# A change to a kernel

A Trainium2 kernel in raw Bass. Each change is traced through the code before it is run; then its result is given, and at the end why.

## The inputs

From the reference program:

~~~python
D_MODEL = 1024
BATCH = 1
SEQ = 256
DEPTH = 2
DEC_BATCH = 8
DEC_SEQ = 1
PAST_LEN = 2048
PAGE_SIZE = 128
MIX_DIM = 2 * D_MODEL
RWKV_DIM = MIX_DIM // 2
RWKV_HEAD = 64
RWKV_HEADS = RWKV_DIM // RWKV_HEAD
DECAY_LORA = 64
AAA_LORA = 64
GATE_LORA = 160
RWKV_PROJ = 3 * RWKV_DIM + DECAY_LORA + AAA_LORA + GATE_LORA
RWKV_GN_EPS = 64e-5
SC_DIM = MIX_DIM // 4
SC_WIDTH = 3
SC_PROJ = 3 * SC_DIM
SSM_DIM = MIX_DIM // 4
SSM_HEADDIM = 64
SSM_HEADS = SSM_DIM // SSM_HEADDIM
SSM_GROUPS = 2
SSM_STATE = 128
SSM_CONV = 4
SSM_CONV_DIM = SSM_DIM + 2 * SSM_GROUPS * SSM_STATE
SSM_PROJ = SSM_DIM + SSM_CONV_DIM + SSM_HEADS
SSD_CHUNK = 128
IN_COLS = RWKV_PROJ + SC_PROJ + SSM_PROJ
D_FF = 2816
NORM_EPS = 1e-6
kernel_name = 'hymba_rwkv7_shortconv_mamba2_macaron_step'
~~~

The reference program's inputs, by name, type and shape:

~~~text
x_prompt: float32 [1, 256, 1024]
x_sample: float32 [8, 1, 1024]
state_rwkv_shift: float32 [2, 8, 3360]
state_rwkv_wkv: float32 [2, 8, 16, 64, 64]
state_sc_buf: float32 [2, 8, 2, 512]
state_ssm_conv: float32 [2, 8, 3, 1024]
state_ssm: float32 [2, 8, 8, 64, 128]
norm_ffn1: float32 [2, 1024]
ffn1_w_in: float32 [2, 1024, 5632]
ffn1_w_out: float32 [2, 2816, 1024]
norm_mix: float32 [2, 1024]
w_in: float32 [2, 1024, 6440]
rwkv_mu: float32 [2, 3360]
rwkv_w0: float32 [2, 1024]
rwkv_w2: float32 [2, 64, 1024]
rwkv_a0: float32 [2, 1024]
rwkv_a2: float32 [2, 64, 1024]
rwkv_g2: float32 [2, 160, 1024]
rwkv_k_k: float32 [2, 1024]
rwkv_k_a: float32 [2, 1024]
rwkv_r_k: float32 [2, 16, 64]
rwkv_ln_w: float32 [2, 1024]
rwkv_ln_b: float32 [2, 1024]
sc_conv_w: float32 [2, 3, 512]
sc_norm: float32 [2, 512]
ssm_conv_w: float32 [2, 4, 1024]
ssm_conv_b: float32 [2, 1024]
ssm_dt_bias: float32 [2, 8]
ssm_A_log: float32 [2, 8]
ssm_D: float32 [2, 8]
ssm_norm: float32 [2, 512]
w_out: float32 [2, 2048, 1024]
norm_ffn2: float32 [2, 1024]
ffn2_w_in: float32 [2, 1024, 5632]
ffn2_w_out: float32 [2, 2816, 1024]
norm_final: float32 [1024]
~~~

## The kernel

This version passes the check below. Parts that the changes do not touch are left out, as marked.

~~~python
from contextlib import ExitStack
import numpy as np
import concourse.bass as bass
from concourse import mybir
F32 = mybir.dt.float32
F32R = mybir.dt.float32r
ALU = mybir.AluOpType
ACT = mybir.ActivationFunctionType
AX = mybir.AxisListType
P = 128
D = 1024
T = 256
NS = 8
N = T + NS
# ... lines 15 to 18 left out
HS = 64
RT = 8
RWKV_PROJ = 3 * D + 64 + 64 + 160
XT = 27
SC = 512
ST = SC // P
# ... lines 25 to 29 left out
NCH = T // C
# ... lines 31 to 35 left out
ROWS_A = (("norm_mix", 8), ("norm_ffn2", 8), ("rwkv_mu", 27), ("rwkv_w0", 8), ("rwkv_a0", 8),
          ("rwkv_k_k", 8), ("rwkv_k_a", 8), ("rwkv_r_k", 8), ("rwkv_ln_w", 8), ("rwkv_ln_b", 8))
# ... lines 38 to 45 left out
def shape_constants():
    i = np.arange(P)
    same = (i[:, None] // C) == (i[None, :] // C)
    parts = {}
# ... lines 50 to 55 stand in the diff
    def level_t(b):
        return (k // (2 * b) == j // (2 * b)) & (k % (2 * b) >= b) & (j % (2 * b) < b)
    parts["first"] = level_t(1) * 1.0
    parts["levels"] = np.concatenate([level_t(b) for b in LEVELS], 1) * 1.0
    t = np.arange(T)
    parts["neg"] = np.concatenate([np.where(t[None, :] >= i[:, None], 0.0, -1e30),
                                   np.where(i[None, :] >= i[:, None], 0.0, -1e30)], 1)
    parts["scan"] = np.tile((np.arange(C + 1) > 0) * 1.0, NCH)[None, :].repeat(P, 0)
    at, where = 0, {}
    for name, a in parts.items():
# ... lines 66 to 73 left out
class Part:
# ... lines 75 to 80 left out
    def finish(self):
        while self.slot is not None:
            self.slot = next(self.program, None)
# ... lines 84 to 92 left out
    def s(self, name):
        if name not in self.named:
            self.named[name] = self.sem(name)
        return self.named[name]
# ... lines 97 to 109 left out
class Stream:
# ... lines 111 to 147 left out
    def split_hi(self, act, n):
        if n >= len(self.halves):
            return
        p, _, w, k = self.halves[n]
        if p >= len(self.resident):
            act.wait_ge(self.loaded[(p - len(self.resident)) % self.raw_ring], self.landed[p])
        if n >= self.RING:
            act.wait_ge(self.used, n - self.RING + 1)
        act.activation(self.hi[n % self.RING][:, 0:k, 0:w], self._raw(n), ACT.Copy).then_inc(self.hi_ready, 1)
# ... lines 157 to 191 left out
class Env:
    def const(self, name):
        at, n = CONST_WHERE[name]
        return self.cst[:, at:at + n]
    def col(self, name, i=0, n=1):
        return self.cols[:, COL[name] + i:COL[name] + i + n]
class Norm(Follower):
    def __init__(self, st, env, tag, gain, bank, h_hi, h_lo, rs, sq, rt, x_ready=None):
        self.env, self.gain, self.bank, self.x_ready = env, gain, bank, x_ready
# ... lines 201 to 213 left out
    def act_square(self, act):
        if self.x_ready is not None:
            act.wait_ge(self.x_ready, KT)
        act.activation(self.sq[:], self.env.x[:], ACT.Square).then_inc(self.squared, 1)
    def dve_fold(self, dve):
        dve.wait_ge(self.squared, 1)
        for i, w in enumerate((4, 2, 1)):
            if i:
                dve.wait_ge(self.folded, i)
            dve.tensor_tensor(self.sq[:, 0:w], self.sq[:, 0:w], self.sq[:, w:2 * w], ALU.add).then_inc(self.folded, 1)
    def pe_mean(self, pe):
        pe.wait_ge(self.folded, 3)
        pe.matmul(self.env.ps[:, self.bank, 0:N], self.env.const("mean"), self.sq[:, 0], start=True, stop=True).then_inc(self.summed, 1)
# ... lines 227 to 238 left out
    def __init__(self, st, env, layer, x_ready=None):
        self.env, self.layer, self.x_ready = env, layer, x_ready
# ... lines 241 to 282 left out
class Ffn:
    def __init__(self, st, env, tag, ws, base, norm, place, bank_free, following=None, side=None, mean_after=1, h_made=False):
        self.env, self.ws, self.base, self.norm, self.bank_free = env, ws, base, norm, bank_free
# ... lines 286 to 300 left out
        ws, base, buf = self.ws, self.base, self.buf
# ... lines 302 to 329 left out
    def dve(self, dve):
        ws, base, buf, env, rs = self.ws, self.base, self.buf, self.env, self.norm.rs
# ... lines 332 to 361 left out
        for mt in range(KT):
# ... lines 363 to 372 left out
            dve.scalar_tensor_tensor(out=env.x[:, mt], in0=pr[:, mt % 2], scalar=0.5, in1=env.x[:, mt],
                                     op0=ALU.mult, op1=ALU.add).then_inc(self.x_added, 1)
# ... lines 375 to 389 left out
        ws, base, env, norm = self.ws, self.base, self.env, self.norm
# ... lines 391 to 419 left out
        self.env = env
# ... lines 421 to 456 left out
        env, ps = self.env, self.env.ps
# ... lines 458 to 472 left out
        env, ps = self.env, self.env.ps
# ... lines 474 to 548 left out
        self.env, self.d, self.x_ready = env, d, x_ready
# ... lines 550 to 554 left out
        env = self.env
# ... lines 556 to 561 left out
        env = self.env
# ... lines 563 to 569 left out
        env, ident = self.env, self.env.const("ident")
# ... lines 571 to 575 left out
        env, ident = self.env, self.env.const("ident")
# ... lines 577 to 596 left out
        env = self.env
# ... lines 598 to 605 left out
        env = self.env
# ... lines 607 to 614 left out
        env, y = self.env, self.d["y_prompt"][0].rearrange("(a p) f -> a p f", p=P)
# ... lines 616 to 643 left out
def front_stage(nc, env, mix, layer, d):
    with Stage(nc, f"front{layer}") as st:
        s, ps, at = st.s, env.ps, mix.place
        ident, mean, head = env.const("ident"), env.const("mean"), env.const("head")
# ... lines 648 to 665 left out
        ws = Stream(st, KT, pieces, halves, raw_ring=3, resident=env.first_raw, made=(env.first_hi, env.first_lo), on_dve={*range(0, base, 2), *range(1, len(halves), 2),
                                                                    *range(base + 4, base + 14, 2), *range(base + 26, base + 43, 2),
                                                                    *range(base + 48, base + H, 2)})
        order = [m for kind, m in tiles if kind in ("rwkv", "tail")]
# ... lines 670 to 708 left out
        with nc.Block() as block:
# ... lines 710 to 928 left out
            def _(dve):
# ... lines 930 to 976 left out
                def side(dve):
# ... lines 978 to 1010 left out
                    for c in range(2):
                        dve.tensor_tensor(xdt[:, c], ps[:, B + c, :].rearrange("p (h e) -> p h e", h=8),
                                          tok[:, 2 + c].unsqueeze(2).to_broadcast([P, 8, HS]), ALU.mult).then_inc(s("xdt_done"), 1)
                    for j in range(4):
                        yield 14 + 2 * j
                        for h in (2 * j, 2 * j + 1):
# ... lines 1017 to 1020 left out
                            dve.scalar_tensor_tensor(out=seg[:, h % 2, 0:T], in0=ps[:, A, c0:c0 + T], scalar=tok[:, 0, h:h + 1],
                                                     in1=neg[:, 0:T], op0=ALU.subtract, op1=ALU.add).then_inc(s("seg_done"), 1)
                            dve.scalar_tensor_tensor(out=seg[:, h % 2, T:384], in0=ps[:, A, c0 + P:c0 + T], scalar=tok[:, 1, h:h + 1],
                                                     in1=neg[:, T:384], op0=ALU.subtract, op1=ALU.add).then_inc(s("seg_done"), 1)
# ... lines 1025 to 1039 left out
                    for m in range(4):
                        dve.scalar_tensor_tensor(out=ym[:, m, 0:T], in0=xa[:, m, 0:T], scalar=env.dcol[:, m:m + 1],
                                                 in1=ps[:, B + m // 2, (m % 2) * T:(m % 2) * T + T], op0=ALU.mult,
                                                 op1=ALU.add).then_inc(s("y_done"), 1)
# ... lines 1044 to 1049 left out
                    for i in range(4):
# ... lines 1051 to 1055 left out
                        dve.wait_ge(s("u_done"), ST)
                        done = conv_prompt(dve, s("uconv"), acc[:, i, 0:T], u[:, i], lambda j: env.col("sc_conv_w", 4 * j + i), 3, done)
                    for m in range(4):
                        yield 28 + 2 * m + m // 2
                        if m == 3:
                            dve.wait_ge(s("sc_ms"), 1)
                            dve.tensor_scalar(sc_root[:], ps[:, EB, 0:N], D / SC, NORM_EPS, ALU.mult, ALU.add).then_inc(s("sc_read"), 1)
# ... lines 1063 to 1096 left out
                    for g in range(2):
                        dve.wait_ge(s("ssm_ms"), g + 1)
                        dve.tensor_scalar(root[:, g], ps[:, B + g, 0:N], D / 256, NORM_EPS, ALU.mult, ALU.add).then_inc(s("ssm_read"), 1)
                    def cumulate(p):
# ... lines 1101 to 1104 left out
                        dve.tensor_tensor_scan(mix.cum[:, p].rearrange("p c t -> p (c t)"), env.const("scan"),
                                               mix.cum[:, p].rearrange("p c t -> p (c t)"), 0.0, ALU.mult,
                                               ALU.add).then_inc(s("cum_sum"), 1)
# ... lines 1108 to 1178 left out
            def _(pe):
# ... lines 1180 to 1185 left out
                def side(pe):
# ... lines 1187 to 1286 left out
                    for slot in range(39, 51):
# ... lines 1288 to 1301 left out
                        if slot < 43:
                            for p in (2 * slot - 78, 2 * slot - 77):
# ... lines 1304 to 1308 left out
                                pe.matmul(ps[:, B + p % 2, 0:N], head, nrm[:, p], start=True, stop=True).then_inc(s("norm_ps"), 1)
                        for p in {44: (0, 1), 46: (2, 3), 49: (4, 5), 50: (6, 7)}.get(slot, ()):
# ... lines 1311 to 1315 left out
                            pe.matmul(ps[:, B + p % 2, 0:N], head, rk[:, p % 2], start=True, stop=True).then_inc(s("bonus_ps"), 1)
# ... lines 1317 to 1334 left out
    mix = Mix()
    with ExitStack() as ctx:
        aligned = lambda a: (a + 31) // 32 * 32
        xs_at, ys_at, mix.xs, mix.ys = env.xs_at, env.ys_at, env.xs, env.ys
        def rounded(name, address, first):
            return nc.alloc_sbuf_tensor_at(f"{name}_{layer}", [P, RT, N], F32R, offset=address + 4 * N * first)
        mix.short_hi, mix.short_lo = rounded("short_hi", xs_at, 8), rounded("short_lo", ys_at, 0)
        mix.y_hi, mix.y_lo = rounded("y_hi", xs_at, 16), rounded("y_lo", xs_at, 0)
# ... lines 1343 to 1360 left out
def back_stage(nc, env, mix, layer, d):
    LV, V = len(LEVELS), 5
    KK, DEC, MB, KEY, REC = range(V)
    with Stage(nc, f"back{layer}") as st:
        s, ps, at = st.s, env.ps, mix.place
# ... lines 1366 to 1368 left out
        pq = st.sb("decays", [P, 2, 2, NCH, C + 1])
# ... lines 1370 to 1391 left out
        rows = st.sb("sample_rows", [P, V, NS, HS])
        prod, outer = st.sb("prod", [P, NS, HS]), st.sb("outer", [P, 2, NS, HS])
        sav = st.sb("sample_sa", [P, NS])
        state, fin = st.sb("sample_wkv", [P, 2, NS, HS]), st.sb("final_state", [C, 2, P])
        r, k, v = mix.xs[:, 0:8], mix.xs[:, 8:16], mix.xs[:, 16:24]
        ident, cau, eye2 = env.const("ident"), env.const("cau2"), env.const("eye2")
        first, levels = env.const("first"), env.const("levels")
# ... lines 1399 to 1401 left out
        fout = d["p_wkv"][layer, 0].rearrange("(m h) i j -> m i h j", h=2)
        STEPS = 8
# ... lines 1404 to 1416 stand in the diff
            return sum(1 for (pair, j), n in copied.items() if j and n <= copied[p, i])
        def load_row(e, m, n):
            for h in range(2):
                e.dma_start(rows[half[h], n].rearrange("p b j -> p (b j)"),
# ... lines 1421 to 1427 stand in the diff
            for c in range(KT // 2):
                halves += [(len(pieces), off * P, P, KT) for off in range(2)]
# ... lines 1430 to 1433 left out
        ws = Stream(st, KT, pieces, halves, raw_ring=3, on_dve={*range(1, len(halves), 2), *range(OUT_HALVES + 4, len(halves), 2)}, buffers=(
            [at(f"out_raw{i}", o, [P, KT, 2 * P]) for i, o in enumerate((12288, 37760, 29184))],
            [at(f"out_hi{i}", o, [P, KT, P], F32R) for i, o in enumerate((0, 4096, 8192, 20736))],
            [at(f"out_lo{i}", o, [P, KT, P], F32R) for i, o in enumerate((24832, 63104, 67200, 71296))]))
# ... lines 1438 to 1448 left out
        with nc.Block() as block:
            @block.sync
            def _(sp):
# ... lines 1452 to 1454 left out
                for n in range(V):
                    sp.dma_start(row_mem[n].rearrange("f b j -> b f j"),
                                 flat[n * NS:(n + 1) * NS, 0:D].rearrange("b (f j) -> b f j", j=HS)).then_inc(s("scratch"), 16)
# ... lines 1458 to 1462 left out
                for m in range(RT):
# ... lines 1464 to 1467 left out
                    for n, used in ((KK, 1), (DEC, 3), (MB, 4), (KEY, 0), (REC, 7)):
                        if n == KEY:
                            sp.wait_ge(s("key_row_used"), m + 1)
                        else:
                            sp.wait_ge(s("step"), STEPS * m + used)
                        if m + 1 < RT:
                            load_row(sp, m + 1, n)
                        if n == KEY:
                            sp.wait_ge(s("step"), STEPS * m + 6)
# ... lines 1477 to 1489 left out
            def _(pool):
# ... lines 1491 to 1504 left out
                def level(p, i):
                    n = order_of[p, i]
                    if n >= 2:
                        pool.wait_ge(s("t1_ps"), n - 1)
                    pool.tensor_tensor(lev[:, n % 2], gm[:, p % 3, :, 0],
                                       levels[:, i * C:(i + 1) * C].unsqueeze(1).to_broadcast([P, 4, C]),
                                       ALU.mult).then_inc(s("lev_done"), 1)
                def key_row(m):
                    pool.wait_ge(s(f"row{KEY}_in"), 32 * (m + 1))
                    if m:
                        pool.wait_ge(s("step"), STEPS * (m - 1) + 6)
                    pool.tensor_tensor(outer[:, 1], rows[:, KEY], v[:, m, T:N].unsqueeze(2).to_broadcast([P, NS, HS]),
                                       ALU.mult).then_inc(s("key_row_used"), 1)
                def short_split_lo(q):
                    pool.wait_ge(s("short_hi"), q + 1)
                    c = slice(2 * q, 2 * q + 2)
                    pool.tensor_tensor(short_lo[:, c], mix.ys[:, c], short_hi[:, c].bitcast(F32), ALU.subtract).then_inc(s("short_lo"), 1)
                for g in range(RT + 1):
                    b = g - 1
                    if g < RT:
                        pool.wait_ge(s("masked"), 2 * g + 2)
                        if g >= 3:
# ... lines 1527 to 1553 stand in the diff
                ffn.pool(pool)
            @block.scalar
            def _(act):
                def decays(p):
                    if p >= 3:
                        act.wait_ge(s("weighed"), 4 * (p - 2))
                    for i, sign in enumerate((-DECAY, DECAY)):
                        act.activation(pq[:, p % 2, i], mix.cum[:, p], ACT.Exp, scale=sign).then_inc(s("pq_done"), 1)
                def tokens(p, part):
                    act.wait_ge(s("tok_ps"), 2 * p + part + 1)
                    if part == 0:
                        act.activation(tok[:, p % 3, 0:2].rearrange("p a c f -> p (a c f)"), ps[:, GB, :], ACT.Copy).then_inc(s("tok_in"), 1)
                    else:
                        act.activation(tok[:, p % 3, 2].rearrange("p c f -> p (c f)"), ps[:, GB + 1, 0:T], ACT.Copy).then_inc(s("tok_in"), 1)
                        act.activation(rw[:, p % 2, :, 1].rearrange("p (h c) f -> p h c f", h=2),
                                       ps[:, GB + 1, T:2 * T].rearrange("p (c h f) -> p h c f", c=2, h=2), ACT.Copy).then_inc(s("tok_in"), 1)
                def t1_copy(p, i):
                    n = order_of[p, i]
                    act.wait_ge(s("t1_ps"), n + 1)
                    if n >= 2:
                        act.wait_ge(s("u_ps"), n - 1)
                    act.activation(t1[:, n % 2].rearrange("p q t -> p (q t)"), ps[:, T1B, 0:4 * C], ACT.Copy).then_inc(s("t1_in"), 1)
                def x_copy(p, i):
                    if i:
                        act.wait_ge(s("u_ps"), order_of[p, i - 1] + 1)
                    else:
                        act.wait_ge(s("x_ps"), p + 1)
                    act.activation(x[:, p % 2].rearrange("p q t -> p (q t)"), ps[:, XB + p % 2, 0:4 * C], ACT.Copy).then_inc(s("x_in"), 1)
                def rv_copy(p):
                    act.wait_ge(s("rv_ps"), p + 1)
                    act.activation(rw[:, p % 2, :, 0], ps[:, WB, 0:4 * C].rearrange("p (q f) -> p q f", q=4), ACT.Copy).then_inc(s("rv_in"), 1)
                def uw_copy(p):
                    act.wait_ge(s("uw_ps"), p + 1)
                    act.activation(uw[:].rearrange("p q a f -> p (q a f)"), ps[:, WB, :], ACT.Copy).then_inc(s("uw_in"), 1)
                def state_copy(p, c):
                    n = 4 * p + c
                    act.wait_ge(s("st_ps"), n + 1)
                    act.activation(state_at[:, c], ps[:, EB + c % 2, G0 + c // 2 * C:G0 + c // 2 * C + C], ACT.Copy,
                                   scale=cend[:, p, c:c + 1]).then_inc(s("st_in"), 1)
# ... lines 1593 to 1603 left out
                def short_split_hi(q):
                    c = slice(2 * q, 2 * q + 2)
                    if q == 0:
                        act.wait_ge(s("weighed"), 4 * (RT - 1))
# ... lines 1608 to 1617 stand in the diff
                def inverse_roots(first_pair, end, batch):
                    c = slice(first_pair, end)
# ... lines 1620 to 1624 left out
                def shift_rows(i):
                    w = min(4, XT - 4 * i) * P
                    act.wait_ge(s("shift_ps"), i + 1)
                    if i >= 4:
                        act.wait_ge(s(f"shift_stored{i % 4}"), 32)
                    act.activation(sh_rows[:, i % 4, 0:w], ps[0:9, SHIFT_BANK[i], 0:w], ACT.Copy).then_inc(s("shift_rows_done"), 1)
                def shift_store(i):
                    c = slice(512 * i, min(512 * i + 512, RWKV_PROJ))
                    w = c.stop - c.start
                    act.wait_ge(s("shift_rows_done"), i + 1)
                    act.dma_start(d["p_shift"][layer][0:1, c], sh_rows[0:1, i % 4, 0:w]).then_inc(s(f"shift_stored{i % 4}"), 16)
                    act.dma_start(d["s_shift"][layer][:, c], sh_rows[1:9, i % 4, 0:w]).then_inc(s(f"shift_stored{i % 4}"), 16)
# ... lines 1637 to 1641 left out
                act.wait_ge(s("cend"), 1)
                for g in range(RT + 2):
# ... lines 1644 to 1721 stand in the diff
                    if g == 1:
                        shift_rows(6)
                        shift_store(5)
                        shift_store(6)
                    if c >= 0:
                        state_copy(c, 3)
                        y_copy(c)
                    if g == RT - 1:
                        for i in range(4):
                            act.wait_ge(s(f"shift_stored{i}"), 32 if i == 3 else 64)
                        ws.split_hi(act, 0)
                        ws.split_hi(act, 1)
# ... lines 1734 to 1741 left out
                act.activation(v[:, EARLY:RT - 1], v[:, EARLY:RT - 1], ACT.Ln, bias=env.eps[:, 1:2], scale=1.0 / HS).then_inc(s("var_ln"), 1)
                final_copy(RT - 1)
                act.wait_ge(s("var_ps"), RT)
                act.activation(v[:, RT - 1], ps[:, WB, 0:N], ACT.Ln, bias=env.eps[:, 1:2], scale=1.0 / HS).then_inc(s("var_ln"), 1)
# ... lines 1746 to 1760 left out
            def _(dve):
                def mask(p, h):
                    dve.wait_ge(s("g_ps"), p + 1)
                    dve.tensor_tensor(gm[:, p % 3, 2 * h:2 * h + 2].rearrange("p c (a k) t -> p (c a) (k t)", a=2),
                                      ps[:, GB + h, :].rearrange("p (a t) -> p a t", a=4),
                                      cau[:].unsqueeze(1).to_broadcast([P, 4, 2 * C]), ALU.mult).then_inc(s("masked"), 1)
                def start(p):
                    dve.wait_ge(s("first_done"), p + 1)
                    dve.tensor_tensor(xt[:, p % 3], xt[:, p % 3], eye2.unsqueeze(1).to_broadcast([P, 4, C]),
                                      ALU.add).then_inc(s("start"), 1)
                def turn_blocks(p, i):
                    flat = lambda a: a.rearrange("p q t -> p (q t)")
                    dve.wait_ge(s("x_in"), copied[p, i])
                    dve.transpose(flat(xt[:, p % 3]), flat(x[:, p % 2])).then_inc(s("xt_in"), 1)
                def finish(p):
                    dve.wait_ge(s("u_ps"), order_of[p, 4] + 1)
                    dve.tensor_tensor(xt[:, p % 3], xt[:, p % 3], ps[:, XB + p % 2, 4 * C:8 * C].rearrange("p (q t) -> p q t", q=4),
                                      ALU.add).then_inc(s("xt_up"), 1)
                def transfer(p):
                    by_chunk = lambda a: a.rearrange("p (c o) t -> p o c t", o=2)
                    banks = lambda c0: ps[:, EB:EB + 2, c0:c0 + P].rearrange("p o (c t) -> p o c t", c=2)
                    dve.wait_ge(s("transfer_ps"), p + 1)
                    dve.tensor_tensor(by_chunk(carry[:]), banks(M0), eye2.unsqueeze(1).unsqueeze(1).to_broadcast([P, 2, 2, C]),
                                      ALU.add).then_inc(s("transfer_in"), 1)
                    dve.tensor_tensor(by_chunk(read[:]), banks(R0), by_chunk(a_r(p)[:, 1].rearrange("p (c t) -> p c t", t=C)),
                                      ALU.add).then_inc(s("transfer_in"), 1)
                wide = lambda a: a.unsqueeze(2).to_broadcast([P, NS, HS])
                def step(m, i):
                    st0, n = state[:, m % 2], STEPS * m + i
                    if n:
                        dve.wait_ge(s("step"), n)
# ... lines 1792 to 1803 left out
                    elif i == 4:
                        op = dve.tensor_tensor(st0, st0, outer[:, 0], ALU.add)
                    elif i == 5:
                        dve.wait_ge(s("key_row_used"), m + 1)
                        op = dve.tensor_tensor(st0, st0, outer[:, 1], ALU.add)
                    elif i == 6:
                        dve.wait_ge(s(f"row{REC}_in"), 32 * (m + 1))
                        op = dve.tensor_tensor(prod[:], st0, rows[:, REC], ALU.mult)
# ... lines 1812 to 1832 stand in the diff
                    dve.tensor_tensor(y_lo[:, p], r[:, p], y_hi[:, p].bitcast(F32), ALU.subtract).then_inc(s("y_lo"), 1)
                mask(0, 0)
# ... lines 1835 to 1880 stand in the diff
                        ws.split_lo(dve, 1)
# ... lines 1882 to 1885 left out
                for p in range(2, EARLY):
# ... lines 1887 to 1893 stand in the diff
                ws.split_lo(dve, 7)
# ... lines 1895 to 1899 left out
                for mt in range(KT):
# ... lines 1901 to 1905 left out
                    dve.tensor_tensor(env.x[:, mt], ps[:, OUT_BANK[mt], 0:N], env.x[:, mt], ALU.add).then_inc(s("x_added"), 1)
# ... lines 1907 to 1914 left out
            def _(pe):
                def turn(p, part):
                    pe.wait_ge(s("masked"), 2 * p + 1 + part)
                    src = [b_k(p)[:, 0], b_k(p)[:, 1]] if part == 0 else [v[:, p], a_r(p)[:, 0]]
                    for i, x0 in enumerate(src):
                        for cp in range(2):
                            at = (2 * i + cp) * P
                            mm = pe.transpose(ps[:, GB + part, at:at + P], x0[:, cp * P:(cp + 1) * P], ident)
                    mm.then_inc(s("tok_ps"), 1)
# ... lines 1924 to 1943 left out
                def turn_x(p):
                    pe.wait_ge(s("start"), p + 1)
                    if p == 0:
                        pe.wait_ge(s("turned"), 2)
                    elif p >= 2:
                        pe.wait_ge(s("xt_up"), p - 1)
                    for q in range(4):
                        for w in half:
                            mm = pe.matmul(ps[w, XB + p % 2, q * C:(q + 1) * C], xt[w, p % 3, q], eye2[w], start=q == 0, stop=False,
                                           skip_group_check=True)
                    mm.then_inc(s("x_ps"), 1)
                def level_t1(p, i):
                    n = order_of[p, i]
                    pe.wait_ge(s("lev_done"), n + 1)
                    pe.wait_ge(s("x_in"), copied[p, i])
                    if n:
                        pe.wait_ge(s("t1_in"), n)
                    blocks(T1B, 0, lev[:, n % 2], x[:, p % 2]).then_inc(s("t1_ps"), 1)
                def level_u(p, i):
                    n = order_of[p, i]
                    pe.wait_ge(s("t1_in"), n + 1)
                    if i:
                        pe.wait_ge(s("xt_in"), turned_blocks(p, i))
                    if i < LV - 1:
                        blocks(XB + p % 2, 0, xt[:, p % 3], t1[:, n % 2], False, i == LV - 2).then_inc(s("u_ps"), 1)
                    else:
                        blocks(XB + p % 2, 4 * C, t1[:, n % 2], xt[:, p % 3]).then_inc(s("u_ps"), 1)
                def gv(p):
                    if p == 0:
                        pe.wait_ge(s("shift_rows_done"), 1)
                    pe.wait_ge(s("masked"), 2 * p + 2)
                    pe.wait_ge(s("tok_in"), 3 * p + 2)
                    if p:
                        pe.wait_ge(s("uw_in"), p)
                    if p >= 2:
                        pe.wait_ge(s("var_in"), p - 1)
                    for q in range(4):
                        for w in half:
                            mm = pe.matmul(ps[w, WB, q * C:(q + 1) * C], gm[w, p % 3, q, 2], tok[w, p % 3, 2, q % 2, half[q // 2]],
                                           start=True, stop=True)
                    mm.then_inc(s("rv_ps"), 1)
                def solve(p):
                    pe.wait_ge(s("xt_up"), p + 1)
                    pe.wait_ge(s("rv_in"), p + 1)
                    pe.wait_ge(s("tok_in"), 3 * p + 3)
                    for q in range(4):
                        for w in half:
                            mm = pe.matmul(ps[w, WB, q * P:(q + 1) * P], xt[w, p % 3, q],
                                           rw[w, p % 2, q].rearrange("p a f -> p (a f)"), start=True, stop=True)
                    mm.then_inc(s("uw_ps"), 1)
# ... lines 1994 to 1998 left out
                def transfer(p):
# ... lines 2000 to 2048 left out
                def mean_of(p):
                    pe.wait_ge(s("y_in"), p + 1)
                    pe.wait_ge(s("step"), STEPS * (p + 1))
# ... lines 2052 to 2060 stand in the diff
                        pe.wait_ge(s("short_hi"), 4)
                        pe.wait_ge(s("short_lo"), 4)
# ... lines 2063 to 2087 left out
                for g in range(RT + 2):
                    b, c, p = g - 1, g - 2, g - 3
                    if 0 <= b < RT:
                        level_t1(b, 2)
# ... lines 2092 to 2159 stand in the diff
                variance_of(RT - 1)
                turn_final(RT - 1)
                short(6)
                short(7)
# ... lines 2164 to 2181 left out
        env = Env()
        env.cst = sb("cst", [P, sum(n for _, n in CONST_WHERE.values())])
        env.x = sb("x", [P, KT, N])
        env.eps = sb("eps", [P, 3])
        env.cols = sb("cols", [P, NCOLS])
        env.omu = sb("one_minus_mu", [P, XT])
        env.oka = sb("one_minus_ka", [P, RT])
        env.shift = sb("shift_state", [P, XT, NS])
        env.scb = sb("sc_state", [P, ST, 2 * NS])
        env.conv = sb("conv_state", [P, 8, 3 * NS])
        env.heads = sb("ssm_heads", [8, 5])
        env.dcol = sb("ssm_d", [P, 4])
        env.gains = sb("gains", [P, (DEPTH + 1) * KT])
        env.ps = ctx.enter_context(nc.psum_tensor("ps", [P, 8, 512], F32))
        env.xs_at = (nc.sbuf_base + 31) // 32 * 32
        env.xs = sb("xs", [P, XT, N])
        env.ys_at = (nc.sbuf_base + 31) // 32 * 32
        env.ys = sb("y_short", [P, MT - RT, N])
        carried = lambda name, at, cols, dt: nc.alloc_sbuf_tensor_at(name, [P, KT, cols], dt, offset=at)
        env.in_hi, env.in_lo = carried("in_h_hi", env.xs_at, N, F32R), carried("in_h_lo", env.xs_at + 4 * KT * N, N, F32R)
        env.first_hi = nc.alloc_sbuf_tensor_at("first_hi", [P, KT, P], F32R, offset=(nc.sbuf_base + 31) // 32 * 32 + ZONE + 72960)
        env.first_lo = carried("first_lo", env.xs_at + 8 * KT * N + 1056, 2 * P, F32R)
        env.fin_x, env.fin_sq = carried("fin_x", env.xs_at, N, F32), carried("fin_squares", env.xs_at + 4 * KT * N, N, F32)
        flat = lambda name, at, shape: nc.alloc_sbuf_tensor_at(name, shape, F32, offset=at)
        env.fin_sum = flat("fin_squares_sum", env.xs_at + 8 * KT * N, [P, N])
        env.fin_rows, env.fin_sample_rows = flat("fin_rows", env.xs_at + 8 * KT * N + 1056, [P, 2, D]), flat("fin_sample_rows", env.ys_at, [NS, D])
        env.fin_rs, env.fin_rt = flat("fin_rs", env.ys_at + 4 * D, [P, 4]), flat("fin_root", env.ys_at + 4 * D + 32, [P, 4])
        env.first_raw = [carried("first_raw0", env.xs_at + 8 * KT * N + 1056, 2 * P, F32), carried("first_raw1", env.ys_at, 2 * P, F32)]
# ... lines 2210 to 2230 left out
~~~

## The check

Each version is built for the chip and then run in the instruction-level simulator with its race detector on. The run must end, and the outputs must be finite and agree with the reference within bounds. A version can fail by a data race, a semaphore race, a deadlock, NaN or inf, wrong values, a read of memory that it has not written, or a refusal by the build. The simulator fills memory that was never written with NaN and refuses most reads of bytes that still belong to an earlier tile. The race detector takes semaphore waits and drains, with what follows from them, as order. Queue order serves between TensorE's matmuls and transposes, except in the row-tile case below; on another engine it does not order a compute instruction's write after an earlier compute instruction's read, whatever the distance. It also counts as data races, when nothing orders them, two engines on one PSUM bank and 32-partition quadrant, reads included; two matmuls from different row tiles of one tiling mode into one bank and quadrant; and two Pool instructions in which different Q7 cores both read or both write the same 16 partitions, the cores being counted from each operand's start partition. A wait on an engine's compute instruction covers its earlier compute instructions. Most reads of SBUF or PSUM bytes last written under another tensor's name are refused, padding included.

## Change 1, to the kernel above

~~~diff
--- before.py
+++ after.py
@@ -50,6 +50,7 @@
     parts["ident"] = np.eye(P)
     parts["mean"] = np.full((P, P), 1.0 / D)
     parts["head"] = same * 1.0
+    parts["centre"] = np.eye(P) - same / HS
     j, k = i[:, None] % C, np.arange(C)[None, :]
     parts["cau2"] = np.concatenate([j < k, j <= k], 1) * 1.0
     parts["eye2"] = (j == k) * 1.0
@@ -1404,13 +1405,13 @@
         M0, R0, G0, Y0 = 0, P, 2 * P, 3 * P
         order_of = {}
         for g in range(RT + 1):
-            order = [(g - 1, 2), (g, 0), (g - 1, 3), (g, 1), (g - 1, 4)]
+            order = [(g - 1, 2), (g - 1, 3), (g, 0), (g - 1, 4), (g, 1)]
             for pair, i in order:
                 if 0 <= pair < RT:
                     order_of[pair, i] = len(order_of)
         copied = {}
         for g in range(RT + 1):
-            for pair, i in [(g, 0), (g - 1, 3), (g, 1), (g - 1, 4), (g, 2)]:
+            for pair, i in [(g - 1, 3), (g, 0), (g - 1, 4), (g, 1), (g, 2)]:
                 if 0 <= pair < RT:
                     copied[pair, i] = len(copied) + 1
         def turned_blocks(p, i):
@@ -1421,7 +1422,7 @@
                             d["row_scratch"][n, 2 * m + h].rearrange("b j -> (b j)").unsqueeze(0).to_broadcast([C, NS * HS])
                             ).then_inc(s(f"row{n}_in"), 16)
         T1B, XB, GB, WB, EB = 0, 1, 3, 5, 6
-        head, dev = env.const("head"), r
+        head, centre = env.const("head"), env.const("centre")
         w_out = d["w_out"][layer].rearrange("(k p) c -> p k c", p=P)
         pieces, halves = [], []
         for kh in (1, 0):
@@ -1527,27 +1528,24 @@
                             pool.wait_ge(s("uw_ps"), g - 2)
                         pool.tensor_tensor(xt[:, g % 3], gm[:, g % 3, :, 0], first[:].unsqueeze(1).to_broadcast([P, 4, C]),
                                            ALU.mult).then_inc(s("first_done"), 1)
-                        level(g, 0)
                     if b >= 0:
+                        level(b, 2)
                         level(b, 3)
                     if g + 1 < RT:
                         weigh(g + 1)
                     if g < RT:
-                        level(g, 1)
-                    if g == RT - 1:
-                        for q in range(3):
-                            short_split_lo(q)
+                        level(g, 0)
                     if b >= 0:
                         level(b, 4)
                     if g == RT:
                         ws.split_lo(pool, 2)
+                    if g < RT:
+                        level(g, 1)
                     if b >= 0:
                         key_row(b)
                     if g == RT - 1:
-                        short_split_lo(3)
-                    if g < RT:
-                        level(g, 2)
-                    if g == RT - 1:
+                        for q in range(4):
+                            short_split_lo(q)
                         ws.split_lo(pool, 0)
                 for n in range(4, OUT_HALVES, 2):
                     ws.split_lo(pool, n)
@@ -1608,10 +1606,10 @@
                         act.wait_ge(s("short_scaled"), 2 * ST)
                     act.activation(short_hi[:, c], mix.ys[:, c], ACT.Copy).then_inc(s("short_hi"), 1)
                 def square(p):
-                    act.wait_ge(s("dev_done"), p + 1)
+                    act.wait_ge(s("mean_ps"), p + 1)
                     if p == 0:
                         act.wait_ge(s("key_row_used"), 1)
-                    act.activation(v[:, p], dev[:, p], ACT.Square).then_inc(s("dev_sq"), 1)
+                    act.activation(v[:, p], ps[:, WB, 0:N], ACT.Square).then_inc(s("dev_sq"), 1)
                 def variance(p):
                     act.wait_ge(s("var_ps"), p + 1)
                     act.activation(v[:, p], ps[:, WB, 0:N], ACT.Copy).then_inc(s("var_in"), 1)
@@ -1644,78 +1642,80 @@
                     b, c, p = g - 1, g - 2, g - 3
                     if g == 0:
                         decays(1)
+                    if c >= 0:
+                        uw_copy(c)
                     if 0 <= b < RT:
                         t1_copy(b, 2)
                     if g == 1:
                         shift_rows(3)
-                    if c >= 0:
-                        uw_copy(c)
                     if g == RT + 1:
                         ws.split_hi(act, 4)
                         ws.split_hi(act, 5)
                     if c >= 1:
                         final_copy(c - 1)
+                    if g and g < RT:
+                        tokens(g, 0)
+                        tokens(g, 1)
+                    if 0 <= b < RT:
+                        x_copy(b, 3)
                     if g < RT:
                         x_copy(g, 0)
-                    if 0 <= b < RT:
-                        x_copy(b, 3)
-                    if g and g + 1 < RT:
-                        decays(g + 1)
+                    if g == 1:
+                        shift_rows(4)
                     if g == RT:
                         act.wait_ge(s("var_in"), EARLY)
                         act.activation(v[:, 0:EARLY], v[:, 0:EARLY], ACT.Ln, bias=env.eps[:, 1:2], scale=1.0 / HS).then_inc(s("var_ln"), 1)
                         inverse_roots(0, EARLY, 1)
                         ws.split_hi(act, 2)
+                    if 0 <= b < RT:
+                        t1_copy(b, 3)
+                    if p >= 0:
+                        square(p)
+                    if 0 <= b < RT:
+                        x_copy(b, 4)
+                    if g == RT - 1:
+                        short_split_hi(0)
+                        short_split_hi(1)
                     if g < RT:
                         t1_copy(g, 0)
                     if g == 0:
                         shift_rows(0)
                         shift_rows(1)
                         shift_rows(2)
+                        tokens(0, 0)
+                        tokens(0, 1)
+                    if c >= 0:
+                        state_copy(c, 0)
                     if g < RT:
-                        tokens(g, 0)
                         x_copy(g, 1)
                     if g < 2:
                         shift_store(3 * g)
-                        if g == 1:
-                            shift_rows(4)
-                    if g == RT - 1:
-                        short_split_hi(0)
-                        short_split_hi(1)
+                    if g + 2 < RT:
+                        decays(g + 2)
+                    if p >= 0:
+                        variance(p)
                     if 0 <= b < RT:
-                        t1_copy(b, 3)
-                    if g < RT:
-                        tokens(g, 1)
-                    if p >= 0:
-                        square(p)
-                    if 0 <= b < RT:
-                        x_copy(b, 4)
+                        t1_copy(b, 4)
+                    if c >= 0:
+                        state_copy(c, 1)
+                    if g == 1:
+                        shift_rows(5)
+                        shift_store(4)
                     if g == RT - 1:
                         short_split_hi(2)
                         short_split_hi(3)
                     if g == RT + 1:
                         ws.split_hi(act, 6)
+                    if g == RT:
+                        ws.split_hi(act, 3)
                     if g < RT:
                         t1_copy(g, 1)
-                    if c >= 0:
-                        state_copy(c, 0)
-                    if g == 1:
-                        shift_rows(5)
-                        shift_store(4)
-                    if g == RT:
-                        ws.split_hi(act, 3)
-                    if p >= 0:
-                        variance(p)
-                    if g < RT:
-                        x_copy(g, 2)
-                    if 0 <= b < RT:
-                        t1_copy(b, 4)
-                    if c >= 0:
-                        state_copy(c, 1)
                     if 0 <= b < RT:
                         rv_copy(b)
                     if c >= 0:
                         state_copy(c, 2)
+                    if g < RT:
+                        x_copy(g, 2)
                     if g == 0:
                         shift_store(1)
                         shift_store(2)
@@ -1812,21 +1812,16 @@
                     else:
                         op = dve.tensor_reduce(r[:, m, T:N], prod[:], AX.X, ALU.add)
                     op.then_inc(s("step"), 1)
-                def centre(p):
-                    dve.wait_ge(s("mean_ps"), p + 1)
-                    dve.scalar_tensor_tensor(out=dev[:, p], in0=ps[:, WB, 0:N], scalar=-1.0 / HS, in1=r[:, p],
-                                             op0=ALU.mult, op1=ALU.add).then_inc(s("dev_done"), 1)
                 def gated(p):
-                    dve.wait_ge(s("dev_done"), p + 1)
+                    dve.wait_ge(s("dev_sq"), p + 1)
                     dve.wait_ge(s("bonus_gated"), p + 1)
-                    dve.scalar_tensor_tensor(out=mix.g[:, p], in0=dev[:, p], scalar=env.col("rwkv_ln_w", p), in1=mix.g[:, p],
+                    dve.scalar_tensor_tensor(out=mix.g[:, p], in0=ps[:, WB, 0:N], scalar=env.col("rwkv_ln_w", p), in1=mix.g[:, p],
                                              op0=ALU.mult, op1=ALU.mult).then_inc(s("dev_gated"), 1)
                 def normed(p):
                     dve.wait_ge(s("rstd"), 1 if p < EARLY else 2)
                     dve.wait_ge(s("dev_gated"), p + 1)
                     dve.tensor_tensor(mix.g[:, p], mix.g[:, p], rstd[:, p], ALU.mult).then_inc(s("normed"), 1)
                     dve.wait_ge(s("normed"), p + 1)
-                    dve.wait_ge(s("dev_sq"), p + 1)
                     dve.tensor_tensor(r[:, p], mix.g[:, p], mix.bonus[:, p], ALU.add).then_inc(s("y_out"), 1)
                 def y_split_lo(p):
                     dve.wait_ge(s("y_hi"), p + 1)
@@ -1835,46 +1830,45 @@
                 mask(0, 1)
                 for g in range(RT + 2):
                     b, c, p = g - 1, g - 2, g - 3
+                    if 0 <= b < RT:
+                        turn_blocks(b, 2)
                     if g < RT:
                         start(g)
                     if 0 <= b < RT:
+                        step(b, 0)
+                    if c >= 0:
+                        transfer(c)
+                    if 0 <= b < RT:
                         turn_blocks(b, 3)
-                        step(b, 0)
+                        step(b, 1)
                     if g == RT + 1:
                         ws.split_lo(dve, 3)
-                    if c >= 0:
-                        transfer(c)
+                    if p >= 0:
+                        gated(p)
+                    if 0 <= b < RT:
+                        turn_blocks(b, 4)
+                        step(b, 2)
                     if g < RT:
                         turn_blocks(g, 1)
                     if 0 <= b < RT:
-                        step(b, 1)
-                    if p >= 0:
-                        centre(p)
+                        step(b, 3)
+                    if g + 1 < RT:
+                        mask(g + 1, 0)
+                        mask(g + 1, 1)
                     if 0 <= b < RT:
-                        step(b, 2)
-                        turn_blocks(b, 4)
-                        step(b, 3)
-                    if p >= 0:
-                        gated(p)
-                    if g < RT:
-                        turn_blocks(g, 2)
+                        step(b, 4)
+                        step(b, 5)
+                        finish(b)
                     if g < 4:
                         for m in (2 * g, 2 * g + 1):
                             dve.scalar_tensor_tensor(out=mix.bonus[:, m], in0=mix.bonus[:, m], scalar=env.col("rwkv_ln_b", m),
                                                      in1=mix.g[:, m], op0=ALU.add, op1=ALU.mult).then_inc(s("bonus_gated"), 1)
-                    for i in range(3) if g == 0 else range(3, 2 * ST) if g == 1 else ():
+                    for i in range(2 * g, 2 * g + 2) if g < ST else ():
                         gain = env.col("sc_norm", i) if i < ST else env.col("ssm_norm", i - ST)
                         factor = sc_root[:] if i < ST else root[:, (i - ST) // 2]
                         dve.scalar_tensor_tensor(out=mix.ys[:, i], in0=mix.ys[:, i], scalar=gain, in1=factor,
                                                  op0=ALU.mult, op1=ALU.mult).then_inc(s("short_scaled"), 1)
                     if 0 <= b < RT:
-                        step(b, 4)
-                    if g + 1 < RT:
-                        mask(g + 1, 0)
-                        mask(g + 1, 1)
-                    if 0 <= b < RT:
-                        step(b, 5)
-                        finish(b)
                         step(b, 6)
                         step(b, 7)
                     if g == RT - 1:
@@ -1887,7 +1881,6 @@
                     normed(p)
                 y_split_lo(0)
                 y_split_lo(1)
-                centre(RT - 1)
                 gated(RT - 1)
                 for p in range(2, EARLY):
                     y_split_lo(p)
@@ -2052,9 +2045,10 @@
                     pe.wait_ge(s("uw_in"), min(p + 2, RT))
                     if p:
                         pe.wait_ge(s("var_in"), p)
-                    pe.matmul(ps[:, WB, 0:N], head, r[:, p], start=True, stop=True).then_inc(s("mean_ps"), 1)
+                    pe.matmul(ps[:, WB, 0:N], centre, r[:, p], start=True, stop=True).then_inc(s("mean_ps"), 1)
                 def variance_of(p):
                     pe.wait_ge(s("dev_sq"), p + 1)
+                    pe.wait_ge(s("dev_gated"), p + 1)
                     pe.matmul(ps[:, WB, 0:N], head, v[:, p], start=True, stop=True).then_inc(s("var_ps"), 1)
                 def short(mt, part=None):
                     if mt == 0:
@@ -2092,68 +2086,70 @@
                     if g == 1:
                         shift_turn(3)
                         shift_turn(4)
-                    if c >= 0:
-                        solve(c)
                     if c >= 1:
                         turn_final(c - 1)
-                    if g == RT + 1:
-                        short(2)
-                    if g < RT:
-                        turn_x(g)
+                    if g and g < RT:
+                        turn(g, 0)
+                        turn(g, 1)
+                    if g == RT:
+                        short(0)
                     if 0 <= b < RT:
                         level_u(b, 2)
                     if g < RT:
-                        level_t1(g, 0)
-                        turn(g, 0)
-                    if g == RT:
-                        short(0)
+                        turn_x(g)
                     if c >= 0:
                         transfer(c)
+                    if g == RT + 1:
+                        short(2)
+                    if 0 <= b < RT:
+                        level_t1(b, 3)
                     if p >= 0:
                         mean_of(p)
+                    if 0 <= b < RT:
+                        level_u(b, 3)
                     if g < RT:
-                        level_u(g, 0)
-                    if 0 <= b < RT:
-                        level_t1(b, 3)
-                    if g < RT:
-                        turn(g, 1)
+                        level_t1(g, 0)
+                    if g == 0:
+                        turn(0, 0)
+                        turn(0, 1)
                     if g == RT + 1:
                         short(3)
                     if c >= 0:
                         own_outputs(c)
-                    if 0 <= b < RT:
-                        level_u(b, 3)
-                    if g < RT:
-                        level_t1(g, 1)
-                    if c >= 0:
                         own_states(c)
                     if g == 1:
                         shift_turn(5)
                         shift_turn(6)
-                    if p >= 0:
-                        variance_of(p)
-                    if g == RT:
-                        short(1)
                     if g < RT:
-                        level_u(g, 1)
+                        level_u(g, 0)
                     if 0 <= b < RT:
                         level_t1(b, 4)
                     if c >= 0:
                         chunk(c, 1)
+                    if g == RT:
+                        short(1)
                     if g + 1 < RT:
                         gram(g + 1)
+                    if p >= 0:
+                        variance_of(p)
                     if 0 <= b < RT:
-                        gv(b)
+                        level_u(b, 4)
+                    if g < RT:
+                        level_t1(g, 1)
                     if g == RT + 1:
                         short(4, range(0, 3))
                     if c >= 0:
                         chunk(c, 2)
+                    if 0 <= b < RT:
+                        gv(b)
+                    if g < RT:
+                        level_u(g, 1)
                     if g == RT + 1:
                         short(4, range(3, 6))
-                    if 0 <= b < RT:
-                        level_u(b, 4)
                     if c >= 0:
                         chunk(c, 3)
+                    if 0 <= b < RT:
+                        solve(b)
                 short(4, range(6, 8))
                 mean_of(RT - 1)
                 short(5)
~~~

### Trace

1. The hunks, in order.
   - Constants: `centre`, [128,128] fp32, joins `cst` (512 B per partition).
   - Tables: `order_of` and `copied` are re-ordered.
   - Names: `dev` (an alias of `r`) goes and `centre` is bound.
   - Pool: `level(b, 2)` moves to the next trip, `level(g, 0)` goes after `weigh(g + 1)`, and the short splits move to the end.
   - ACT: `square` reads `ps[:, WB, 0:N]` after `mean_ps`; the trip is re-ordered; `decays(g + 2)` replaces `decays(g + 1)`.
   - DVE: `centre(p)` and `dev_done` go, `gated` reads WB after `dev_sq`, `normed` loses its `dev_sq` wait, and the trip is re-ordered.
   - PE: `mean_of` uses `centre`, `variance_of` also waits on `dev_gated`, `turn` moves up, and `solve(b)` ends the trip.

2. The numerics. `np.eye(P) - same / HS` is symmetric, so `lhsT.T @ rhs` gives r minus its block mean. That is the old `r - head r / 64`, provided chunk blocks equal head blocks, as the existing `head` use with scale 1/HS already requires. `gated` has one PSUM tensor input, one SBUF tensor and a [P,1] pointer. The Trainium skill allows VectorE one PSUM tensor input, so the operands are legal. `square` reads PSUM on ACT into SBUF, also legal. The lines that load `cst` are left out; the table walks `parts.items()`. The space total cannot be formed.

3. Do all four queues use the new level order? For g=1 the table gives (0,2),(0,3),(1,0),(0,4),(1,1). Pool issues `level(0,2)`, `(0,3)`, `(1,0)`, `(0,4)`, `(1,1)`. PE issues t1 and u in that sequence, and ACT's `t1_copy` likewise. At g=0 only (0,0),(0,1) exist, indices 0 and 1; g=1 gives 2 to 6. At g=8 only (7,2),(7,3),(7,4) remain. All agree.

4. `copied` for g=1 is (0,3),(1,0),(0,4),(1,1),(1,2). ACT's x copies come in that order. Without level 0, `turned_blocks` expects (0,3),(0,4),(1,1),(1,2). DVE does (0,2),(0,3),(0,4),(1,1), then (1,2) as the first of the next trip. The sequence is the same; only the trip boundary shifts.

5. The WB bank, middle trip g=4 (b=3, c=2, p=1).
   - `mean_of(1)` waits `uw_in` 3; `uw_copy(2)` at ACT's top makes it 3. It waits `var_in` 1 and step 16.
   - `square(1)` waits `mean_ps` 2. `gated(1)` waits `dev_sq` 2, so ACT and DVE do not read the bank together.
   - `variance_of(1)` waits `dev_sq` 2 and `dev_gated` 2, so neither reader is overwritten. `variance(1)` raises `var_in` to 2.
   - `gv(3)` waits `var_in` 2 and `uw_in` 3, both met. `solve(3)` waits `rv_in` 4, after `rv_copy(3)`.
   - At g=5 `mean_of(2)` waits `uw_in` 4, after `uw_copy(3)`.
   At the end `mean_of(7)` waits `uw_in` 8 and `var_in` 7. The bank is serial throughout.

6. Is the `dev_sq` wait removed from `normed` still needed? Its write to `r[:, p]` must follow the mean matmul's read. `dev_gated` p+1 implies `dev_sq` p+1, which implies `mean_ps` p+1. Order remains. The write of `v[:, p]` in `square` needs `key_row(p)` finished: `mean_of(p)` waits step 8(p+1), whose step 5 waited `key_row_used` p+1.

7. `pq` slots. `decays(g + 2)` writes slot g%2. At g=0 `decays(2)` has no explicit wait and writes slot 0. It needs none: the first call in this stage is `decays(1)`, which writes slot 1, so this is the first write of slot 0. At g=1 `decays(3)` waits `weighed` 4. What `weighed` counts is in left-out lines; `short_split_hi` waits 28 before overwriting the k tiles, which fits pairs 1 to 7, so 4 fits pair 1. At g the wait is 4g, met by `weigh(g)` in Pool's trip g-1: no cycle.

8. A cycle within one trip? PE at g=4:
   - `turn(4)` needs `masked` 10, done by DVE in trip 3.
   - `level_u(3,2)` needs `t1_copy` and `turn_blocks(3,2)`, each at its queue's top.
   - `turn_x(4)` needs `start(4)` and `xt_up` 3, from trip 3.
   - `level_u(3,3)` needs `turn_blocks(3,3)`, behind DVE's `transfer(2)`, whose PE part is earlier.
   - `chunk(2,1)` needs `state_copy(2,0)`, behind `t1_copy(4,0)`, whose matmul precedes.
   - `gram(5)` precedes `variance_of(1)`; DVE's masks follow `gated(1)`, which needs `square(1)` only.
   - `gv(3)` follows `variance_of(1)`; `variance(1)` on ACT precedes `rv_copy(3)`.
   - `solve(3)` needs `finish(3)`, behind step 5 and `key_row(3)`, which Pool reaches after `level(4,1)`. That level needs only `t1_ps` up to (4,0).
   No cycle in the printed waits. The waits inside `weigh` are left out; a wait there on `own_outputs(c)` would matter, since `level(g, 0)` now follows it, but nothing printed shows one. `transfer(c)`, whose DVE part reads `a_r(c)`, has its PE part before `level_t1(g, 0)` on PE and so stays clear.

9. Slots. `turn(g,1)` leads `tokens(g,1)` into `rw[g%2]`, last read by `solve(g-2)`, now at the end of PE's trip g-1 and ahead of `turn` on the same queue. `tok[g%3]` was last read for pair g-3 in trip g-1, also earlier. `xt[g%3]` is refilled after `uw_ps` g-2, that is `solve(g-3)`. `gm[(g+1)%3]` is written after `gram(g+1)`, still behind `own_outputs(c)` and a full set of levels of pair g-2.

10. XB and T1B. `level_u(b,3)` waits `xt_in`, which follows `x_copy(b,3)`; pairs b and g lie in different XB banks. `level_t1` waits `t1_in` n. Does `turn_final(c-1)` lose cover? Formerly `level_t1(g,0)`, waiting on `x_in`, came before `turn(g,0)` and `transfer(c)`, so it put `final_copy` first. Now it comes after both. The bank of `turn_final` and the waits in `transfer` are left out, so this point is left open.

11. The tail. Shift copies: `shift_rows(4)` needs store 0, issued in trip 0; rows 5 and 6 need stores 1 and 2, also trip 0. `short_scaled` reaches 8 at g=3 (two per trip), before ACT waits 8 at g=7. All short splits finish in trip 7, before `short(0)` in trip 8. `split_hi(4)` and `(5)` need uses 1 and 2, from `short(0)` and `short(1)` in trip 8. `gated(7)` waits `square(7)`, which no longer needs DVE, so DVE's removed `centre` leaves no dangling `dev_done` wait in the printed lines.

12. Weighed: no fault is established. The riskiest new access is two engines reading WB, `square` on ACT and `gated` on DVE. It is closed by `dve.wait_ge(s("dev_sq"), p + 1)` and, for the next writer, `pe.wait_ge(s("dev_gated"), p + 1)`. The residual risk is `final_copy` against the moved PE writes, a possible bank race in unseen lines. The forecast is a pass.

Verdict before the run: it passes the check (chance of passing: 69 in 100).

### Result

The version passed the check. It also gave the right result on a Trainium2 chip.

## Why change 1 passed

A near version deadlocked:

~~~text
DeadlockException: Deadlock detected!
simulate(): machine quiescent with 11 timeline(s) still parked — deadlock:
  Core 0: PL waits for ACT, ACT waits for PE, PE waits for PL.
  Core 0: PL is stuck at I-6517 (TensorTensor, kernel.py:1522): back0_short_hi (Sem221) is 2 and must be >= 3. ACT I-6966 (Activation, kernel.py:1610) would add 1, but comes 4 instructions after I-6960, where ACT is stuck; 1 more instruction would add to it.
  Core 0: ACT is stuck at I-6960 (Activation, kernel.py:1618): back0_var_ps (Sem194) is 4 and must be >= 5. PE I-10014 (Matmult, kernel.py:2055) would add 1, but comes 14 instructions after I-9998, where PE is stuck; 3 more instructions would add to it.
[cut]
~~~

From that version to this one:

~~~diff
--- before.py
+++ after.py
@@ -1536,7 +1536,4 @@
                     if g < RT:
                         level(g, 0)
-                    if g == RT - 1:
-                        for q in range(3):
-                            short_split_lo(q)
                     if b >= 0:
                         level(b, 4)
@@ -1548,6 +1545,6 @@
                         key_row(b)
                     if g == RT - 1:
-                        short_split_lo(3)
-                    if g == RT - 1:
+                        for q in range(4):
+                            short_split_lo(q)
                         ws.split_lo(pool, 0)
                 for n in range(4, OUT_HALVES, 2):
~~~

The easiest place to break is Pool's trip g=7. Pool runs `level(6, 2)`, `level(6, 3)`, `level(7, 0)`, `level(6, 4)`, `level(7, 1)` and `key_row(6)`, and only then `for q in range(4):` / `short_split_lo(q)`.

The near version put three splits ahead of `level(b, 4)`. The message shows Pool there needing `short_hi` 3 at value 2, the split for q=2. `short_split_hi(2)` stands behind `variance(4)` on ACT, which needs `var_ps` 5. On PE, `variance_of(4)` stands behind `level_t1(6, 4)`, which needs `lev_done` from the `level(6, 4)` that Pool had not issued. PE's exact instruction is cut, so `level_t1(6, 4)` is likely. The rule, from code and message: each queue stops at its first unmet wait, so a wait must not precede the work that leads to it.

In the passing version Pool issues `level(6, 4)` first, so PE can reach `variance_of(4)` and ACT can reach `short_split_hi(2)`. PE's waits for `short_lo` belong to `short`, first called at g=8, so nothing printed for trip 7 waits for these splits.

The shared WB bank is kept in order by `dve.wait_ge(s("dev_sq"), p + 1)` in `gated` and `pe.wait_ge(s("dev_gated"), p + 1)` in `variance_of`.

The trace in hindsight. The forecast was right. Step 5 closed the WB readers soundly, but the deadlock search in step 8 walked only g=4. The critical place, Pool's splits at g=7 against `variance(4)` on ACT, was never traced; step 11 says only "All short splits finish in trip 7".

Step 8 is also false in saying that `gated(1)` "needs `square(1)` only": the code also has `dve.wait_ge(s("bonus_gated"), p + 1)`, a wait for 2, already met on DVE at g=0. Step 11 likewise overstates in saying that `square(7)` "no longer needs DVE": it has no `dev_done` wait now, but its `mean_ps` wait still rests, through `mean_of(7)`, on DVE's `step` reaching 64.

Steps 2, 7, 10 and 11 rested partly on left-out lines: the loading of `cst`, what `weighed` counts, the bank of `turn_final`, and what raises `used`. The pass shows no fault from step 10's open doubt about `final_copy` or step 8's about `weigh`.

To carry over. When several engine queues are re-ordered together, trace the trips with extra conditional work, here g=7, and check that no wait stands ahead of work its own producer depends on through another engine.
